# A change to a kernel

A Trainium2 kernel in raw Bass. Each change is traced through the code before it is run; then its result is given, and at the end why.

## The inputs

From the reference program:

~~~python
D_MODEL = 1024
BATCH = 1
SEQ = 256
DEPTH = 2
CHUNK = 64
Q_BLOCK = 128
MLA_HEADS = 8
Q_LORA = 384
KV_LORA = 256
QK_NOPE = 64
QK_ROPE = 32
V_HEAD = 64
ROPE_THETA = 10000.0
MLSTM_HEADS = 8
MLSTM_HEAD_DIM = 64
MLSTM_W = MLSTM_HEADS * MLSTM_HEAD_DIM
MLSTM_CONV = 4
D_FF = 2816
FFN_CONV = 3
MLA_W = MLA_HEADS * V_HEAD
IN_SIZES = (Q_LORA, KV_LORA, QK_ROPE,
            MLSTM_W, MLSTM_W, MLSTM_W, MLSTM_W,
            MLSTM_HEADS, MLSTM_HEADS,
            D_MODEL, D_MODEL)
IN_COLS = sum(IN_SIZES)
DEPTH_2 = 1
GRID_W = 64
CTX_LEN = 256
HEAD_DIM = D_MODEL // 16
A_HEADS = 4
B_HEADS = 4
C_HEADS = 8
A_WIDTH = A_HEADS * HEAD_DIM
B_WIDTH = B_HEADS * HEAD_DIM
C_WIDTH = C_HEADS * HEAD_DIM
MIX_WIDTH = A_WIDTH + B_WIDTH + C_WIDTH
HGRN_CHUNK = 16
HGRN_F_FLOOR = 1e-20
RWKV_W_RANK = 64
RWKV_A_RANK = 64
RWKV_G_RANK = 128
RWKV_LN_EPS = 64e-5
NA_WIN_ROWS = 8
NA_WIN_COLS = 16
NA_COL_BLOCK = 16
NA_KEY_COLS = NA_COL_BLOCK + NA_WIN_COLS
N_GROUPS = 4
D_EXPERT = 512
def setup_inputs(seed=0):
    out = dict(first_inputs(seed))
    for name, value in second_inputs(seed + 1).items():
        if name != "x":
            out[name + "_2"] = value
    return out
def setup_inputs(seed=0):
    import zlib
    import numpy as np
    out = dict(_drawn_inputs(seed))
    spreads = {}
    factors = {'norm_mix_w': 7.831,
     'q_norm_w': 8.0,
     'kv_norm_w': 8.0,
     'mlstm_conv_b': 23.409,
     'mlstm_head_norm_w': 8.0,
     'norm_ffn_w': 5.479,
     'ffn_conv_b': 5.765,
     'norm1_gain_2': 8.0,
     'norm2_gain_2': 40.008,
     'b_ada_2': 3.024,
     'hgrn_gn_gain_2': 64.0,
     'rwkv_w_up_2': 28.832,
     'rwkv_a0_2': 8.0,
     'rwkv_kk_scale_2': 200.0,
     'rwkv_k_a_2': 8.0,
     'rwkv_ln_gain_2': 200.0,
     'rwkv_ln_bias_2': 200.0,
     'na_q_gain_2': 64.0,
     'na_k_gain_2': 64.0,
     'na_rpb_2': 200.0,
     'b_router_group_2': 64.0,
     'b_router_expert_2': 64.0,
     'ctx_2': 4.313,
     'c_ctx_2': 6.004,
     'rwkv_w0_2': 8.0}
    for name, (base, spread) in spreads.items():
        noise = np.random.default_rng([zlib.crc32(name.encode()), seed]).standard_normal(out[name].shape)
        drawn = base * np.exp(spread * noise) if base else spread * noise
        out[name] = jnp.asarray(drawn.astype(out[name].dtype))
    for name, factor in factors.items():
        out[name] = (out[name] * factor).astype(out[name].dtype)
    return out
~~~

## The kernel

This version passes the check below. Parts that the changes do not touch are left out, as marked.

~~~python
from contextlib import ExitStack, contextmanager
import numpy as np
import concourse.bass as bass
from concourse import mybir
F32 = mybir.dt.float32
F32R = mybir.dt.float32r
I32 = mybir.dt.int32
ALU = mybir.AluOpType
ACT = mybir.ActivationFunctionType
AX_X = mybir.AxisListType.X
P = 128
DM = 1024
KD = DM // P
SEQ = 256
TT = SEQ // P
# ... lines 16 to 18 left out
Q_LORA, KV_LORA, ROPE = 384, 256, 32
# ... lines 20 to 31 left out
HD = 64
A_W = A_HEADS * HD
B_AT = 5 * A_W
B_PROJ = 3 * A_W + 4 * 64 + 128
B_TILES = B_PROJ // P
# ... lines 37 to 39 left out
GROUPS, PER_GROUP = 4, 8
EXPERTS = GROUPS * PER_GROUP
D_EXP = 512
RW_CHUNK = 64
NTOK = 2 * SEQ
# ... lines 45 to 50 left out
LEVELS = (1, 2, 4, 8, 16, 32, 64)
# ... lines 52 to 71 left out
        self.ps = ctx.enter_context(nc.psum_tensor("ps", [P, 8, 512], F32))
    def sb(self, mem, name, shape, dt=F32):
        self.tensors += 1
        return mem.enter_context(self.nc.sbuf_tensor(f"{name}_{self.tensors}", shape, dt))
# ... lines 76 to 80 left out
        before = self.spent
# ... lines 82 to 91 left out
def products(core, what, n, multiply, evacuate, on_scalar=None, banks=8):
# ... lines 93 to 134 left out
SLOT = KD * 512
STAGES = 2
def split_high(nc, high, x):
    return nc.scalar.activation(high, x, ACT.Copy)
def split_low(nc, low, x, high):
    return nc.vector.tensor_tensor(low, x, high.bitcast(F32), ALU.subtract)
# ... lines 141 to 145 left out
def linear(core, what, xT, w, chunks, evacuate, on_scalar=None, banks=8):
    nc = core.nc
    xT = xT[:, :, :]
    kt = w.shape[0] // P
# ... lines 150 to 153 left out
    before = [sum(len(pieces(i)) for i in range(j)) for j in range(len(chunks) + 1)]
    wv = w.rearrange("(k p) n -> p k n", p=P)
    units = []
    for j, (c0, width, tiles) in enumerate(chunks):
# ... lines 158 to 164 left out
        xs = [core.sb(mem, f"{what}_x{n}", [P, kt, tokens], F32R) for n in ("high", "low")]
        raw = core.sb(mem, f"{what}_w", [P, STAGES, size])
        parts = [core.sb(mem, f"{what}_w{n}", [P, STAGES, size], F32R) for n in ("high", "low")]
# ... lines 168 to 259 left out
        def _(sp):
            for dst, src in pairs:
                sp.dma_start(dst, src).then_inc(landed, 16)
            sp.wait_ge(landed, 16 * len(pairs))
def inverse_rms(core, what, parts, out, junk, width, eps=EPS):
# ... lines 265 to 282 left out
def head_inverse_rms(core, what, x, sq, out, tiles, heads, eps=EPS):
# ... lines 284 to 296 left out
        def _(act):
            act.wait_ge(meaned, 1)
            nc.scalar.activation(flat, flat, ACT.Sqrt).then_inc(rooted, 1)
# ... lines 300 to 305 left out
        def _(dve):
            nc.vector.tensor_scalar(xn[:, 0, :], x[:, 0, :], rstd[:, 0:1], None, ALU.mult).then_inc(scaled, 1)
        @block.scalar
        def _(act):
            nc.scalar.activation(xn[:, 1, :], x[:, 1, :], ACT.Copy, scale=rstd[:, 1:2]).then_inc(scaled, 1)
# ... lines 311 to 324 left out
        raw = core.sb(mem, f"{what}_w", [P, slots, KD, 512])
# ... lines 326 to 330 left out
            def _(act):
                nc.scalar.activation(c, c, ACT.Silu).then_inc(silu, 1)
            @block.sync
            def _(sp):
                for j in range(n):
                    if j >= slots:
                        sp.wait_ge(summed, 1 + max(i for i, job in enumerate(jobs) if job[0] == j - slots))
                    sp.dma_start(raw[:, j % slots], wv[:, :, j * 512:(j + 1) * 512]).then_inc(landed[j % slots], 16)
# ... lines 339 to 370 left out
        def _(dve):
            nc.vector.tensor_tensor(diag, ident.unsqueeze(1).to_broadcast([P, KD, P]),
                                    cols.unsqueeze(2).to_broadcast([P, KD, P]), ALU.mult).then_inc(made, 1)
# ... lines 374 to 384 left out
        def _(dve):
            nc.vector.scalar_tensor_tensor(out=out, in0=mod[:, at_scale:at_scale + KD, v], scalar=1.0, in1=norm,
                                           op0=ALU.add, op1=ALU.mult).then_inc(made, 1)
# ... lines 388 to 390 left out
    kt = keys // P
# ... lines 392 to 408 left out
        def _(dve):
            for i in range(n):
                nc.vector.tensor_reduce(top[:, i:i + 1], s[:, i, :], AX_X, ALU.max, negate=True).then_inc(topped, 1)
            dve.wait_ge(exped, n)
            nc.vector.reciprocal(total[:, :], total[:, :]).then_inc(summed, 1)
        @block.scalar
        def _(act):
            for i in range(n):
                act.wait_ge(topped, i + 1)
                nc.scalar.activation(s[:, i, :], s[:, i, :], ACT.Exp, bias=top[:, i:i + 1],
                                     accum_out=total[:, i:i + 1]).then_inc(exped, 1)
# ... lines 420 to 423 left out
    def turned(i, bank, eng, order):
        return copy(nc, eng, pT[:, i, :], bank[:, 0:keys])
# ... lines 426 to 437 left out
def turn_features(core, what, ident, src, tiles, yT, scale=None):
# ... lines 439 to 451 left out
    turns = core.sb(mem, "turns", [P, TT, n])
# ... lines 453 to 478 left out
        def _(act):
            act.wait_ge(reduced, 1)
            nc.scalar.activation(sin, sin, ACT.Sin).then_inc(done, 1)
            nc.scalar.activation(cos, cos, ACT.Sin).then_inc(done, 1)
# ... lines 483 to 491 left out
    nc, ident = core.nc, k["ident"]
# ... lines 493 to 508 left out
            def _(dve):
                for t in range(TT):
                    for j, (a, b) in enumerate(((0, Q_LORA), (Q_LORA, Q_LORA + KV_LORA))):
                        nc.vector.tensor_scalar(lat[:, t, a:b], lat[:, t, a:b], rs[:, 2 * j + t:2 * j + t + 1],
                                                None, ALU.mult).then_inc(scaled, 1)
# ... lines 514 to 544 left out
        def turned(h, bank, eng, order):
            return copy(nc, eng, qkT[:, h, :], bank[0:QK, :])
# ... lines 547 to 554 left out
    nc, ident = core.nc, k["ident"]
# ... lines 556 to 583 left out
            def _(act):
                for j in range(KD):
                    act.wait_ge(tile_done, j + 1)
                    nc.scalar.activation(conv[:, j, :], conv[:, j, :], ACT.Silu).then_inc(silu, 1)
# ... lines 588 to 625 left out
        def turned(i, bank, eng, order):
            return copy(nc, eng, (aT, floor)[i][:, :, :], bank[:, 0:2 * HEADS].rearrange("p (t h) -> p t h", t=TT))
# ... lines 628 to 697 left out
            def _(act):
                nc.scalar.activation(og, og, ACT.Sigmoid).then_inc(og_done, 1)
# ... lines 700 to 724 left out
                def _(pool):
                    nc.gpsimd.memset(qk[:, :, 0:3], 0.0).then_inc(pad_set, 1)
                    nc.gpsimd.memset(vx[:, :, :, HD:HD + 1], 1.0).then_inc(pad_set, 1)
                    pool.wait_ge(pad_set, 2)
                @block.sync
                def _(sp):
                    sp.dma_start(wg[:, :, :], layer_in("w_in").rearrange("(k p) n -> p k n", p=P)[
                        :, :, GATE_AT:BR_AT]).then_inc(gate_w, 16)
                    sp.wait_ge(gate_w, 16)
# ... lines 734 to 780 left out
        dst = x[:, t, j * 512:(j + 1) * 512]
# ... lines 782 to 784 left out
def ffn(core, layer_in, k, fv, hT, g_row, x):
# ... lines 786 to 791 left out
    with ExitStack() as mem:
        hid = [core.sb(mem, f"hid_{n}", [P, FF_TILES, SEQ], F32R) for n in ("high", "low")]
        with ExitStack() as inner:
            xs = [core.sb(inner, f"up_x{n}", [P, KD, SEQ], F32R) for n in ("high", "low")]
            raw = core.sb(inner, "up_w", [P, STAGES, KD, width])
            parts = [core.sb(inner, f"up_w{n}", [P, STAGES, KD, width], F32R) for n in ("high", "low")]
# ... lines 798 to 924 left out
        with ExitStack() as inner:
# ... lines 926 to 930 left out
            parts = [core.sb(inner, f"down_w{n}", [P, STAGES, kts, half], F32R) for n in ("high", "low")]
            cuts = ((0, 3, 8, 15, FF_TILES), (0, 8, 16, FF_TILES))
            chunks = [(c, k0, k1 - k0) for c in range(2) for k0, k1 in zip(cuts[c], cuts[c][1:])]
            with core.stage("down_multiplied", "down_chunk", "down_order", "down_high", "down_low",
# ... lines 935 to 964 left out
                def _(dve):
# ... lines 966 to 978 left out
                    for n, (c, k0, kn) in enumerate(chunks):
                        dve.wait_ge(high, n + 1)
# ... lines 981 to 1022 left out
                def _(dve):
                    for t in range(TT):
                        nc.vector.scalar_tensor_tensor(out=x[:, t, :], in0=x[:, t, :], scalar=rstd[:, t:t + 1],
                                                       in1=k["final"], op0=ALU.mult, op1=ALU.mult).then_inc(own, 1)
# ... lines 1027 to 1045 left out
def hgrn(core, I, k, fv, masks, hT, ycat):
    nc, ident = core.nc, k["ident"]
    with ExitStack() as mem:
# ... lines 1049 to 1082 left out
            def _(act):
                act.wait_ge(own, 1)
                nc.scalar.activation(lb[:, 1, :], lb[:, 0, :], ACT.Exp).then_inc(exped, 1)
        with core.stage("fg_order", "fg_sigmoid", "fg_bounded", "fg_order_s", "fg_logged", "fg_silu") as (
                block, own, sigmoid, bounded, own_s, logged, silu):
            @block.scalar
            def _(act):
# ... lines 1090 to 1094 left out
                nc.scalar.activation(g[:, :, :], g[:, :, :], ACT.Silu).then_inc(silu, 1)
# ... lines 1096 to 1243 left out
def rwkv(core, I, k, fv, masks, consts, hT, ycat):
    nc, ident = core.nc, k["ident"]
    with ExitStack() as mem:
        raw_space = core.sb(mem, "rw_raw", [P, B_TILES * 2 * (SEQ + 2)])
        raw = raw_space[:, :].rearrange("p (j s n) -> p j s n", j=B_TILES, s=2)
        with core.stage("rw_pad") as (block, pad):
            @block.vector
            def _(dve):
                nc.vector.memset(raw[:, :, :, 0:1], 0.0).then_inc(pad, 1)
                nc.vector.memset(raw[:, :, :, SEQ + 1:SEQ + 2], 0.0).then_inc(pad, 1)
# ... lines 1254 to 1257 left out
        X = core.sb(mem, "rw_x", [P, B_TILES, NTOK])
        up = core.sb(mem, "rw_up", [P, 3 * A_W])
# ... lines 1260 to 1262 left out
        S = core.sb(mem, "rw_state", [P, 2, 2, HD])
# ... lines 1264 to 1282 left out
            def _(act):
                act.wait_ge(mixed, 1)
                nc.scalar.activation(X[:, 6, :], X[:, 6, :], ACT.Tanh).then_inc(acted, 1)
                act.wait_ge(mixed, 2)
                nc.scalar.activation(X[:, 8, :], X[:, 8, :], ACT.Sigmoid).then_inc(acted, 1)
# ... lines 1288 to 1290 left out
        kt, rt, kh, ah, k2, a2 = (carve(2, 2, NTOK) for _ in range(6))
# ... lines 1292 to 1393 left out
        def turned(i, bank, eng, order):
            return copy(nc, eng, sources[i // NT4][1][:, i % NT4, :], bank[:, 0:A_W])
        products(core, "rw_turn", 5 * NT4, turn, turned, odd)
        low = Carver(space)
        M1 = low(2, NT4, 4, P)
        N_ = [low(NT4, 4, P)]
        low.at = (8 + 4 + 8) * NTOK
        T_ = low(2, NT4, 4, P)
# ... lines 1402 to 1404 left out
        G = Carver(flat(X[:, :, :]))(2, NT4, 4, P)
# ... lines 1406 to 1417 left out
        def matrix_out(i, bank, eng, order):
            d, t, kind, par = kinds[i]
            dst = (N_[d], M1[:, d], Rk[:, d], Ra[:, d])[kind][:, t if kind < 2 else t - 2]
            a, b = M_OFF["strict" if kind < 2 else "incl"]
            dst = dst.rearrange("p (hp par) t -> p par hp t", par=2)[:, par]
# ... lines 1423 to 1425 left out
        with core.stage("unit") as (block, unit):
            @block.vector
            def _(dve):
                for a in (G, T_):
                    nc.vector.tensor_copy(a.rearrange("p d t h c -> p (d t h) c"),
                                          ident.unsqueeze(1).to_broadcast([P, 32, P])).then_inc(unit, 1)
# ... lines 1432 to 1438 left out
            def _(dve):
                order = Order(dve, own)
                for i in range(2 * NT4):
                    masked(order, *divmod(i, NT4), LEVELS[0])
        for b in LEVELS[:-1]:
# ... lines 1444 to 1452 left out
            if b == 1:
                def first_level(i, bank, eng, order):
# ... lines 1455 to 1457 left out
                    dst = T_[:, d, t].rearrange("p h c -> p (h c)")
# ... lines 1459 to 1462 left out
            last = b == LEVELS[-2]
# ... lines 1464 to 1471 left out
            def second_out(i, bank, eng, order):
# ... lines 1473 to 1475 left out
                dst = (T_, G)[x][:, d, t].rearrange("p h c -> p (h c)")
                return nc.vector.tensor_tensor(dst, dst, bank, ALU.subtract)
            products(core, f"inv{b}_second", len(units), second, second_out)
        low = Carver(flat(P_))
# ... lines 1480 to 1512 left out
                def _(act):
                    act.wait_ge(meaned, 1)
                    nc.scalar.activation(st[:, 1], st[:, 1], ACT.Sqrt).then_inc(rooted, 1)
def rw_sequence(core, S, kt, rt, M1, G, Rk, Ra, vt, k2t, a2t, tot, y, low):
# ... lines 1517 to 1535 left out
    with core.stage(*[f"{n}{d}" for d in range(2) for n in names]) as (block, *sems):
# ... lines 1537 to 1542 left out
        def _(pe):
# ... lines 1544 to 1555 left out
            for n in range(steps):
# ... lines 1557 to 1579 left out
                for d in range(2):
                    c, tile, half = place(n, d)
# ... lines 1582 to 1600 left out
        def _(dve):
            def outputs(n, d):
                c, tile, half = place(n, d)
                dve.wait_ge(y_ready[d], n - 3)
                dst = y[half, d, tile - 2, :].rearrange("p (hp par v) -> p par hp v", par=2, v=HD)
# ... lines 1606 to 1609 left out
            for n in range(steps):
# ... lines 1611 to 1620 left out
                for d in range(2):
                    c, tile, half = place(n, d)
# ... lines 1623 to 1633 left out
def neighbourhood(core, I, k, consts, hT, ycat):
    nc, ident = core.nc, k["ident"]
    with ExitStack() as mem:
# ... lines 1637 to 1672 left out
        def turn(i, bank):
            src, tiles = (q, (0, 1)) if i < 4 else (kx, key_tiles)
# ... lines 1675 to 1677 left out
        def turned(i, bank, eng, order):
            return copy(nc, eng, qT[:, i, :] if i < 4 else kT[:, i - 4, :], bank[:, 0:SEQ if i < 4 else NTOK])
# ... lines 1680 to 1685 left out
TILES = GROUPS + 1
def router(core, I, k, hT, weights, tile_d, tile_i):
    nc = core.nc
    n = GROUPS + EXPERTS
    with ExitStack() as mem:
        w = core.sb(mem, "rt_w", [P, KD, n])
        lg = core.sb(mem, "rt_logits", [P, TT, n])
        place = core.sb(mem, "rt_place", [P, PER_GROUP])
        before = core.sb(mem, "rt_before", [P, P])
        a, b, c, e = (core.sb(mem, f"rt_{i}", [P, TT, PER_GROUP]) for i in "abce")
        pr = weights
# ... lines 1697 to 1703 stand in the diff
        def logit(t, bank):
            for kt in range(KD):
                mm = nc.tensor.matmul(bank[:, 0:n], hT[:, kt, t * P:(t + 1) * P], w[:, kt, :], start=(kt == 0),
                                      stop=(kt == KD - 1))
# ... lines 1708 to 1719 left out
        with core.stage("rt_order", "rt_shift", "rt_exp", "rt_place", "rt_grouped", "rt_ranked", "rt_over",
# ... lines 1721 to 1723 left out
            def _(pool):
                for i in range(PER_GROUP):
                    nc.gpsimd.memset(place[:, i:i + 1], float(i)).then_inc(placed, 1)
                pool.wait_ge(placed, PER_GROUP)
            @block.scalar
            def _(act):
                act.wait_ge(shifted, 1)
                nc.scalar.activation(a[:, :, 0:GROUPS], a[:, :, 0:GROUPS], ACT.Exp).then_inc(exped, 1)
                act.wait_ge(shifted, 2)
                nc.scalar.activation(pr[:, :, :], pr[:, :, :], ACT.Exp).then_inc(exped, 1)
# ... lines 1734 to 1748 left out
            def _(dve):
# ... lines 1750 to 1752 left out
                dve.wait_ge(placed, PER_GROUP)
                order(V.tensor_reduce(col[:, 0], g, AX_X, ALU.max))
                V.tensor_tensor(a[:, :, 0:GROUPS], g, wide(col[:, 0], GROUPS), ALU.subtract).then_inc(shifted, 1)
# ... lines 1756 to 1763 left out
                for gi in range(GROUPS):
                    src = lg[:, :, GROUPS + gi * PER_GROUP:GROUPS + (gi + 1) * PER_GROUP]
# ... lines 1766 to 1772 left out
                V.tensor_tensor(pr[:, :, :], e[:, :, :], wide(col[:, 4], PER_GROUP), ALU.subtract).then_inc(shifted, 1)
# ... lines 1774 to 1792 left out
                order(V.tensor_reduce(col[:, 6], a[:, :, 0:GROUPS], AX_X, ALU.add))
                order(V.tensor_scalar(col[:, 7], col[:, 6], float(P), None, ALU.is_ge))
                V.tensor_tensor(c[:, :, 0:GROUPS], group[:, :, :], wide(col[:, 7], GROUPS), ALU.mult).then_inc(over, 1)
                dve.wait_ge(totalled, 1)
                order(V.tensor_scalar(whole[:, 0:GROUPS], core.ps[:, 1, 0:GROUPS], 1.0, None, ALU.min))
                order(V.tensor_scalar(col[:, 5], col[:, 6], 1.0, None, ALU.add))
# ... lines 1799 to 1812 stand in the diff
                sp.dma_start(tile_d.rearrange("n p t -> p n t"), slot[:, :, :]).then_inc(stored, 16)
# ... lines 1814 to 1819 stand in the diff
    FT = D_EXP // P
    HALF = SLOT // 2
    KH = KD // 2
    plan = []
    for e in range(PER_GROUP):
        plan += [("gate", e), ("up", e)] + ([("down", e - 1)] if e else [])
# ... lines 1826 to 1832 stand in the diff
        key = core.sb(mem, "me_key", [P, TT])
        pick = core.sb(mem, "me_pick", [P, TT, P])
        pick_T = core.sb(mem, "me_pick_T", [P, SEQ])
        cw = core.sb(mem, "me_weight", [P, PER_GROUP])
        xs = [core.sb(mem, f"me_x{n}", [P, KD, P], F32R) for n in ("high", "low")]
        raw = core.sb(mem, "me_w", [P, RAW, SLOT])
        parts = [core.sb(mem, f"me_w{n}", [P, PARTS, HALF], F32R) for n in ("high", "low")]
        hidden = core.sb(mem, "me_hidden", [P, D_EXP])
        hid = [core.sb(mem, f"me_hid{n}", [P, FT, P], F32R) for n in ("high", "low")]
        landed = [mem.enter_context(nc.semaphore(f"expert_landed{i}")) for i in range(RAW)]
        load(core, "iota", [(iota[:, :], I["route"][:, P:2 * P])])
        def fetch(sp, u, group):
# ... lines 1845 to 1868 stand in the diff
                ins = nc.tensor.transpose(bank[:, n * P:(n + 1) * P],
                                          hT[:, KH * half + n, t * P:(t + 1) * P], k["ident"])
            return ins
        def turned(i, bank, eng, order):
            t, half = divmod(i, 2)
# ... lines 1874 to 1955 stand in the diff
                            for n in range(KH):
                                mm = split_product(nc, core.ps[:, int(kind == "up"), :],
# ... lines 1958 to 1968 stand in the diff
                                pe.wait_ge(hid_low, turns)
                            for f in range(FT):
# ... lines 1971 to 1991 stand in the diff
                        if e:
                            act.wait_ge(hid_turned, e)
                        nc.scalar.activation(hidden[:, :], core.ps[:, 0, :], ACT.Silu).then_inc(silu, 1)
                    def turned(e):
                        act.wait_ge(hid_turned, e + 1)
                        if e:
# ... lines 1998 to 2024 stand in the diff
                        nc.vector.scalar_tensor_tensor(out=hidden[:, :], in0=core.ps[:, 1, :], scalar=cw[:, e:e + 1],
                                                       in1=hidden[:, :], op0=ALU.mult, op1=ALU.mult)\
                            .then_inc(hid_done, 1)
                    def turned(e):
# ... lines 2029 to 2055 stand in the diff
    with ExitStack() as mem:
        fvt = core.sb(mem, "second_vectors", [P, n_cols])
        fv = {n: fvt[:, a:b] for n, (a, b) in S_OFF.items()}
        mod = core.sb(mem, "mod2", [P, 48, 2])
        gain = core.sb(mem, "gain2", [P, KD])
# ... lines 2061 to 2067 stand in the diff
        with ExitStack() as mix:
            ycat = core.sb(mix, "ycat", [P, TT, DM])
            with ExitStack() as inner:
# ... lines 2071 to 2098 left out
        y = core.sb(mem, "moe_y", [P, TT, DM])
        gains(core, "gain_ffn", mod, 0, fv["norm2"], gain[:, :], 4 * KD)
        norm_transposed(core, "norm_ffn", k["ident"], x, hT, 0, gain, mod[:, 3 * KD:4 * KD, 0], (rstd, y))
# ... lines 2102 to 2108 stand in the diff
            @block.vector
            def _(dve):
                order = Order(dve, own)
# ... lines 2112 to 2115 left out
def build(nc, I, out, second=True):
    with ExitStack() as ctx:
        core = Core(nc, ctx)
# ... lines 2119 to 2123 left out
        ident = core.sb(ctx, "ident", [P, P])
# ... lines 2125 to 2140 left out
                def _(pool):
                    nc.gpsimd.memset(ones[:, :], 1.0).then_inc(ones_set, 1)
                    pool.wait_ge(ones_set, 1)
# ... lines 2144 to 2152 left out
            def _(sp):
                sp.dma_start(out.rearrange("b (t p) d -> p (b t) d", p=P), x[:, :, :]).then_inc(stored, 16)
                sp.wait_ge(stored, 16)
# ... lines 2156 to 2162 left out
def constants():
    p, q = np.arange(P)[:, None], np.arange(P)[None, :]
    ident = (p == q).astype(np.float32)
# ... lines 2166 to 2178 left out
    half = ROPE // 2
# ... lines 2180 to 2244 left out
    I = {n: nc.dram_tensor(n, v.shape, mybir.dt.from_np(v.dtype), kind="ExternalInput").ap()
         for n, v in arrays.items()}
# ... lines 2247 to 2250 left out
~~~

## The check

Each version is built for the chip and then run in the instruction-level simulator with its race detector on. The run must end, and the outputs must be finite and agree with the reference within bounds. A version can fail by a data race, a semaphore race, a deadlock, NaN or inf, wrong values, a read of memory that it has not written, or a refusal by the build. The simulator fills memory that was never written with NaN and refuses most reads of bytes that still belong to an earlier tile.

## Change 1, to the kernel above

~~~diff
--- before.py
+++ after.py
@@ -1697,7 +1697,7 @@
         pick = [core.sb(mem, f"rt_pick{i}", [P, TT, PER_GROUP]) for i in range(2)]
         group = core.sb(mem, "rt_group", [P, TT, GROUPS])
         col = core.sb(mem, "rt_col", [P, 8, TT])
-        slot = core.sb(mem, "rt_slot", [P, TILES, TT])
+        slot = core.sb(mem, "rt_slot", [P, TILES + 1, TT])
         whole = core.sb(mem, "rt_whole", [P, 8])
         load(core, "router", [(w[:, :, :], I["router"].rearrange("(k p) n -> p k n", p=P)),
                               (before[:, :], I["route"][:, 0:P])])
@@ -1799,14 +1799,16 @@
                 for gi in range(GROUPS):
                     order(V.tensor_tensor(slot[:, gi, :], group[:, :, gi], col[:, 5], ALU.mult))
                 order(V.tensor_scalar(slot[:, 0:GROUPS], slot[:, 0:GROUPS], -1.0, None, ALU.add))
+                order(V.memset(slot[:, TILES], -1.0))
                 V.tensor_scalar(slot[:, GROUPS], col[:, 6], -float(P), None, ALU.add).then_inc(slotted, 1)
                 order(V.tensor_tensor(b[:, 0, 0:GROUPS], whole[:, 0:GROUPS], place[:, 0:GROUPS], ALU.mult))
                 order(V.tensor_copy(e[:, 0, 0:GROUPS], place[:, 0:GROUPS]))
                 order(V.tensor_reduce(e[:, 0, GROUPS:GROUPS + 1], b[:, 0, 0:GROUPS], AX_X, ALU.add))
-                order(V.tensor_reduce(e[:, 0, TILES:TILES + 1], whole[:, 0:GROUPS], AX_X, ALU.add))
-                order(V.tensor_scalar(e[:, 0, TILES:TILES + 1], e[:, 0, TILES:TILES + 1], float(GROUPS), None,
+                order(V.memset(e[:, 0, TILES:TILES + 1], 0.0))
+                order(V.tensor_reduce(e[:, 0, TILES + 1:TILES + 2], whole[:, 0:GROUPS], AX_X, ALU.add))
+                order(V.tensor_scalar(e[:, 0, TILES + 1:TILES + 2], e[:, 0, TILES + 1:TILES + 2], float(GROUPS), None,
                                       ALU.add))
-                order(V.tensor_copy(tile_i[:, :], e[:, 0, 0:TILES + 1]))
+                order(V.tensor_copy(tile_i[:, :], e[:, 0, 0:TILES + 2]))
             @block.sync
             def _(sp):
                 sp.wait_ge(slotted, 1)
@@ -1814,6 +1816,7 @@
                 sp.wait_ge(stored, 16)
 RAW = 4
 PARTS = 4
+AHEAD = 3
 def experts(core, I, k, hT, weights, tile_d, tile_i, y):
     nc = core.nc
     wg, wu, wd = (I[f"w_exp_{n}_2"].rearrange("(g e) a b -> g e a b", e=PER_GROUP) for n in ("gate", "up", "down"))
@@ -1826,7 +1829,10 @@
     plan.append(("down", PER_GROUP - 1))
     halves = [(u, h) for u in range(len(plan)) for h in range(2)]
     done = {(plan[u], h): i + 1 for i, (u, h) in enumerate(halves)}
-    assert len(plan) % RAW == 0 and len(halves) % PARTS == 0
+    n_halves = len(halves)
+    last = PER_GROUP - 1
+    assert len(plan) % RAW == 0 and n_halves % PARTS == 0
+    back_banks = (6, 7, 3, 2)
     with ExitStack() as mem:
         h_tok = core.sb(mem, "me_h", [P, TT, DM])
         iota = core.sb(mem, "me_iota", [P, P])
@@ -1845,24 +1851,57 @@
             kind, e = plan[u % len(plan)]
             w = dict(gate=wg, up=wu, down=wd)[kind]
             kt = FT if kind == "down" else KD
-            sp.dma_start(raw[:, u % RAW].rearrange("p (k n) -> p k n", k=kt),
-                         w[group, e].rearrange("(k p) n -> p k n", p=P)).then_inc(landed[u % RAW], 16)
-        def halved(u, h, which):
-            n = (2 * u + h) % PARTS
+            return sp.dma_start(raw[:, u % RAW].rearrange("p (k n) -> p k n", k=kt),
+                                w[group, e].rearrange("(k p) n -> p k n", p=P))
+        def halved(i, which):
+            u, h = halves[i % n_halves]
+            n = i % PARTS
             if plan[u][0] == "down":
                 return (raw[:, u % RAW].rearrange("p (k n) -> p k n", k=FT)[:, :, 512 * h:512 * (h + 1)],
                         parts[which][:, n].rearrange("p (k n) -> p k n", k=FT))
             return (raw[:, u % RAW].rearrange("p (k n) -> p k n", k=KD)[:, KH * h:KH * (h + 1), :],
                     parts[which][:, n].rearrange("p (k n) -> p k n", k=KH))
+        def choose():
+            return nc.vector.tensor_tensor(pick[:, :, :], iota[:, :].unsqueeze(1).to_broadcast([P, TT, P]),
+                                           key[:, :].unsqueeze(2).to_broadcast([P, TT, P]), ALU.is_equal)
+        def gather(gathered):
+            for i in range(2):
+                for n in range(KH):
+                    kt = KH * i + n
+                    for t in range(TT):
+                        mm = nc.tensor.matmul(core.ps[:, 6 + i, n * P:(n + 1) * P],
+                                              h_tok[:, t, kt * P:(kt + 1) * P], pick[:, t, :],
+                                              start=(t == 0), stop=(t == TT - 1))
+                mm.then_inc(gathered, 1)
+            for t in range(TT):
+                mm = nc.tensor.matmul(core.ps[:, 3, 0:PER_GROUP], pick[:, t, :], weights[:, t, :],
+                                      start=(t == 0), stop=(t == TT - 1))
+            mm.then_inc(gathered, 1)
+        def token_high(i):
+            return split_high(nc, xs[0][:, KH * i:KH * (i + 1), :],
+                              core.ps[:, 6 + i, :].rearrange("p (k n) -> p k n", k=KH))
+        def token_low(i):
+            return split_low(nc, xs[1][:, KH * i:KH * (i + 1), :],
+                             core.ps[:, 6 + i, :].rearrange("p (k n) -> p k n", k=KH),
+                             xs[0][:, KH * i:KH * (i + 1), :])
+        def back_product(j):
+            n, t = divmod(j, TT)
+            return nc.tensor.matmul(core.ps[:, back_banks[j], :], pick_T[:, t * P:(t + 1) * P],
+                                    yg[:, 512 * n:512 * (n + 1)], start=True, stop=True)
+        def add_back(j):
+            n, t = divmod(j, TT)
+            dst = y[:, t, 512 * n:512 * (n + 1)]
+            return nc.vector.tensor_tensor(dst, core.ps[:, back_banks[j], :], dst, ALU.add)
         with core.stage("me_zero") as (block, zeroed):
             @block.vector
             def _(dve):
                 nc.vector.memset(y, 0.0).then_inc(zeroed, 1)
+                nc.vector.memset(pick_T[:, :], 0.0).then_inc(zeroed, 1)
             @block.sync
             def _(sp):
                 for u in range(RAW):
                     sp.sem_clear(landed[u])
-                    fetch(sp, u, 0)
+                    fetch(sp, u, 0).then_inc(landed[u], 16)
         def turn(i, bank):
             t, half = divmod(i, 2)
             for n in range(KH):
@@ -1874,82 +1913,76 @@
             return copy(nc, eng, h_tok[:, t, 512 * half:512 * (half + 1)], bank)
         products(core, "me_turn", 2 * TT, turn, turned, odd)
         yg = hT[:, 0:KH, :].rearrange("p k n -> p (k n)")
+        with core.stage("m0_key", "m0_picked", "m0_gathered", "m0_high", "m0_low", "m0_copied") as (
+                block, key_here, picked, gathered, high, low, copied):
+            @block.sync
+            def _(sp):
+                sp.dma_start(key[:, :], tile_d[0]).then_inc(key_here, 16)
+            @block.tensor
+            def _(pe):
+                pe.wait_ge(picked, 1)
+                gather(gathered)
+            @block.scalar
+            def _(act):
+                for i in range(AHEAD):
+                    if halves[i][1] == 0:
+                        act.wait_ge(landed[halves[i][0]], 16)
+                    src, dst = halved(i, 0)
+                    split_high(nc, dst, src).then_inc(high, 1)
+                for i in range(2):
+                    act.wait_ge(gathered, i + 1)
+                    token_high(i).then_inc(high, 1)
+            @block.vector
+            def _(dve):
+                dve.wait_ge(key_here, 16)
+                choose().then_inc(picked, 1)
+                for bank in (4, 5):
+                    nc.vector.memset(core.ps[:, bank, :], 0.0).then_inc(copied, 1)
+                for i in range(AHEAD):
+                    dve.wait_ge(high, i + 1)
+                    src, dst = halved(i, 1)
+                    split_low(nc, dst, src, halved(i, 0)[1]).then_inc(low, 1)
+                for i in range(2):
+                    dve.wait_ge(high, AHEAD + i + 1)
+                    token_low(i).then_inc(low, 1)
+                dve.wait_ge(gathered, 3)
+                nc.vector.tensor_copy(cw[:, :], core.ps[:, 3, 0:PER_GROUP]).then_inc(copied, 1)
         core.settle()
-        tiles = nc.values_load(tile_i[0:1, TILES:TILES + 1], min_val=GROUPS, max_val=TILES)
+        tiles = nc.values_load(tile_i[0:1, TILES + 1:TILES + 2], min_val=GROUPS, max_val=TILES)
         with nc.Fori(0, tiles, 1) as tile:
-            with core.stage("mg_key", "mg_picked", "mg_gathered", "mg_high", "mg_low", "mg_copied") as (
-                    block, key_here, picked, gathered, high, low, copied):
-                @block.sync
-                def _(sp):
-                    sp.dma_start(key[:, :], tile_d[tile]).then_inc(key_here, 16)
-                @block.vector
-                def _(dve):
-                    dve.wait_ge(key_here, 16)
-                    nc.vector.tensor_tensor(pick[:, :, :], iota[:, :].unsqueeze(1).to_broadcast([P, TT, P]),
-                                            key[:, :].unsqueeze(2).to_broadcast([P, TT, P]), ALU.is_equal)\
-                        .then_inc(picked, 1)
-                    for i in range(2):
-                        dve.wait_ge(high, i + 1)
-                        split_low(nc, xs[1][:, KH * i:KH * (i + 1), :],
-                                  core.ps[:, i, :].rearrange("p (k n) -> p k n", k=KH),
-                                  xs[0][:, KH * i:KH * (i + 1), :]).then_inc(low, 1)
-                    dve.wait_ge(gathered, 4)
-                    nc.vector.tensor_copy(cw[:, :], core.ps[:, 3, 0:PER_GROUP]).then_inc(copied, 1)
-                @block.tensor
-                def _(pe):
-                    pe.wait_ge(picked, 1)
-                    for i in range(2):
-                        for n in range(KH):
-                            kt = KH * i + n
-                            for t in range(TT):
-                                mm = nc.tensor.matmul(core.ps[:, i, n * P:(n + 1) * P],
-                                                      h_tok[:, t, kt * P:(kt + 1) * P], pick[:, t, :],
-                                                      start=(t == 0), stop=(t == TT - 1))
-                        mm.then_inc(gathered, 1)
-                    for t in range(TT):
-                        mm = nc.tensor.transpose(core.ps[:, 2, t * P:(t + 1) * P], pick[:, t, :], k["ident"])
-                    mm.then_inc(gathered, 1)
-                    for t in range(TT):
-                        mm = nc.tensor.matmul(core.ps[:, 3, 0:PER_GROUP], pick[:, t, :], weights[:, t, :],
-                                              start=(t == 0), stop=(t == TT - 1))
-                    mm.then_inc(gathered, 1)
-                @block.scalar
-                def _(act):
-                    for i in range(2):
-                        act.wait_ge(gathered, i + 1)
-                        split_high(nc, xs[0][:, KH * i:KH * (i + 1), :],
-                                   core.ps[:, i, :].rearrange("p (k n) -> p k n", k=KH)).then_inc(high, 1)
-                    act.wait_ge(gathered, 3)
-                    nc.scalar.activation(pick_T[:, :], core.ps[:, 2, 0:SEQ], ACT.Copy).then_inc(copied, 1)
             with core.stage("me_high", "me_low", "me_half", "me_silu", "me_hidden", "me_turned", "me_hid_high",
-                            "me_hid_low", "me_summed", "me_back", "me_added") as (
-                    block, high, low, half_done, silu, hid_done, hid_turned, hid_high, hid_low, summed, back, added):
+                            "me_hid_low", "me_summed", "me_back", "me_added", "me_pick_turned", "me_pick_copied",
+                            "me_key_here", "me_picked", "me_gathered", "me_token_high", "me_token_low",
+                            "me_next0", "me_next1") as (
+                    block, high, low, half_done, silu, hid_done, hid_turned, hid_high, hid_low, summed, back, added,
+                    pick_turned, pick_copied, key_here, picked, gathered, token_highs, token_lows, *next_landed):
                 @block.sync
                 def _(sp):
                     group = sp.value_load(tile_i[0:1, bass.ds(tile, 1)], min_val=0, max_val=GROUPS - 1)
+                    after = sp.value_load(tile_i[0:1, bass.ds(tile + 1, 1)], min_val=0, max_val=GROUPS - 1)
+                    sp.dma_start(key[:, :], tile_d[tile + 1]).then_inc(key_here, 16)
                     for u in range(RAW, len(plan)):
-                        sp.wait_ge(low, 2 * (u - RAW) + 2)
-                        fetch(sp, u, group)
-                    with sp.If(tile + 1 < tiles):
-                        group = sp.value_load(tile_i[0:1, bass.ds(tile + 1, 1)], min_val=0, max_val=GROUPS - 1)
-                        for u in range(len(plan), len(plan) + RAW):
-                            sp.wait_ge(low, 2 * (u - RAW) + 2)
-                            sp.sem_clear(landed[u % RAW])
-                            fetch(sp, u, group)
-                    sp.end_ifs()
+                        if 2 * (u - RAW) + 2 > AHEAD:
+                            sp.wait_ge(low, 2 * (u - RAW) + 2 - AHEAD)
+                        fetch(sp, u, group).then_inc(landed[u % RAW], 16)
+                    for u in range(len(plan), len(plan) + RAW):
+                        sp.wait_ge(low, 2 * (u - RAW) + 2 - AHEAD)
+                        sp.sem_clear(landed[u % RAW])
+                        fetch(sp, u, after).then_inc(next_landed[u % RAW] if u % RAW < 2 else landed[u % RAW], 16)
                 @block.tensor
                 def _(pe):
                     for i, (u, h) in enumerate(halves):
                         kind, e = plan[u]
-                        pe.wait_ge(low, i + 1)
-                        w = [halved(u, h, which)[1] for which in range(2)]
+                        if i >= AHEAD:
+                            pe.wait_ge(low, i + 1 - AHEAD)
+                        w = [halved(i, which)[1] for which in range(2)]
                         if kind == "down":
                             if h == 0:
                                 pe.wait_ge(hid_low, e + 1)
                             for f in range(FT):
                                 mm = split_product(nc, core.ps[:, 4 + h, :], [a[:, f, :] for a in hid],
                                                    [a[:, f, :] for a in w], e == 0 and f == 0,
-                                                   e == PER_GROUP - 1 and f == FT - 1)
+                                                   e == last and f == FT - 1)
                         else:
                             if h == 0 and e:
                                 pe.wait_ge(silu if kind == "gate" else hid_done, e)
@@ -1958,11 +1991,21 @@
                                                    [a[:, KH * h + n, :] for a in xs], [a[:, n, :] for a in w],
                                                    h == 0 and n == 0, h == 1 and n == KH - 1)
                         mm.then_inc(half_done, 1)
+                        if (kind, h, e) == ("gate", 1, 0):
+                            pe.wait_ge(summed, 2)
+                            for j in range(4):
+                                back_product(j).then_inc(back, 1)
+                        if (kind, h, e) == ("up", 1, 0):
+                            pe.wait_ge(added, 1)
+                            for t in range(TT):
+                                mm = nc.tensor.transpose(core.ps[:, 6, t * P:(t + 1) * P], pick[:, t, :], k["ident"])
+                            mm.then_inc(pick_turned, 1)
+                            pe.wait_ge(added, 4)
                         turns = None
                         if (kind, h) == ("gate", 1) and e:
                             turns = e - 1
-                        if (kind, h, e) == ("down", 1, PER_GROUP - 2):
-                            turns = PER_GROUP - 1
+                        if (kind, h, e) == ("down", 1, last - 1):
+                            turns = last
                         if turns is not None:
                             pe.wait_ge(hid_done, turns + 1)
                             if turns:
@@ -1971,21 +2014,21 @@
                                 mm = nc.tensor.transpose(core.ps[:, 2, f * P:(f + 1) * P],
                                                          hidden[:, f * P:(f + 1) * P], k["ident"])
                             mm.then_inc(hid_turned, 1)
-                    for n in range(2):
-                        pe.wait_ge(summed, n + 1)
-                        for t in range(TT):
-                            nc.tensor.matmul(core.ps[:, 2 * n + t, :], pick_T[:, t * P:(t + 1) * P],
-                                             yg[:, 512 * n:512 * (n + 1)], start=True, stop=True).then_inc(back, 1)
-                AHEAD = 3
+                        if (kind, h, e) == ("up", 1, last):
+                            pe.wait_ge(picked, 1)
+                            pe.wait_ge(pick_copied, 1)
+                            gather(gathered)
                 @block.scalar
                 def _(act):
                     def split(i):
-                        u, h = halves[i]
-                        if h == 0:
-                            act.wait_ge(landed[u % RAW], 16 * (u // RAW + 1))
+                        u, h = halves[i % n_halves]
+                        if h == 0 and i >= n_halves:
+                            act.wait_ge(next_landed[u], 16)
+                        elif h == 0:
+                            act.wait_ge(landed[u % RAW], 16 * (u // RAW + (u % RAW >= 2)))
                         if i >= PARTS:
                             act.wait_ge(half_done, i - PARTS + 1)
-                        src, dst = halved(u, h, 0)
+                        src, dst = halved(i, 0)
                         split_high(nc, dst, src).then_inc(high, 1)
                     def gated(e):
                         act.wait_ge(half_done, done[("gate", e), 1])
@@ -1998,27 +2041,29 @@
                             act.wait_ge(half_done, done[("down", e - 1), 1])
                         split_high(nc, hid[0][:, :, :], core.ps[:, 2, :].rearrange("p (f n) -> p f n", f=FT))\
                             .then_inc(hid_high, 1)
-                    for i in range(AHEAD):
-                        split(i)
+                    nc.scalar.activation(yg[:, 0:512], core.ps[:, 4, :], ACT.Copy).then_inc(summed, 1)
                     for i, (u, h) in enumerate(halves):
-                        if i + AHEAD < len(halves):
-                            split(i + AHEAD)
+                        split(i + AHEAD)
                         kind, e = plan[u]
                         if (kind, h) == ("gate", 1):
                             if e:
                                 turned(e - 1)
                             gated(e)
-                        if (kind, h, e) == ("down", 1, PER_GROUP - 2):
-                            turned(PER_GROUP - 1)
-                    act.wait_ge(half_done, done[("down", PER_GROUP - 1), 0])
-                    nc.scalar.activation(yg[:, 0:512], core.ps[:, 4, :], ACT.Copy).then_inc(summed, 1)
+                        if (kind, h, e) == ("up", 1, 0):
+                            act.wait_ge(pick_turned, 1)
+                            nc.scalar.activation(pick_T[:, :], core.ps[:, 6, 0:SEQ], ACT.Copy).then_inc(pick_copied, 1)
+                        if (kind, h, e) == ("down", 0, last - 1):
+                            for half in range(2):
+                                act.wait_ge(gathered, half + 1)
+                                token_high(half).then_inc(token_highs, 1)
+                        if (kind, h, e) == ("down", 1, last - 1):
+                            turned(last)
                 @block.vector
                 def _(dve):
                     def split(i):
-                        u, h = halves[i]
-                        dve.wait_ge(high, i + 1)
-                        src, dst = halved(u, h, 1)
-                        split_low(nc, dst, src, halved(u, h, 0)[1]).then_inc(low, 1)
+                        dve.wait_ge(high, i + 1 - AHEAD)
+                        src, dst = halved(i, 1)
+                        split_low(nc, dst, src, halved(i, 0)[1]).then_inc(low, 1)
                     def multiplied(e):
                         dve.wait_ge(half_done, done[("up", e), 1])
                         dve.wait_ge(silu, e + 1)
@@ -2029,27 +2074,50 @@
                         dve.wait_ge(hid_high, e + 1)
                         split_low(nc, hid[1][:, :, :], core.ps[:, 2, :].rearrange("p (f n) -> p f n", f=FT),
                                   hid[0][:, :, :]).then_inc(hid_low, 1)
-                    for i in range(AHEAD):
-                        split(i)
+                    nc.vector.tensor_copy(yg[:, 512:], core.ps[:, 5, :]).then_inc(summed, 1)
                     for i, (u, h) in enumerate(halves):
-                        if i + AHEAD < len(halves):
-                            split(i + AHEAD)
+                        split(i + AHEAD)
                         kind, e = plan[u]
+                        if (kind, h, e) == ("gate", 1, 0):
+                            for j in range(4):
+                                dve.wait_ge(back, j + 1)
+                                add_back(j).then_inc(added, 1)
                         if (kind, h) == ("up", 1):
                             multiplied(e)
                         if (kind, h) == ("gate", 1) and e:
                             turned(e - 1)
-                        if (kind, h, e) == ("down", 1, PER_GROUP - 2):
-                            turned(PER_GROUP - 1)
-                    dve.wait_ge(half_done, done[("down", PER_GROUP - 1), 1])
-                    dve.wait_ge(summed, 1)
-                    nc.vector.tensor_copy(yg[:, 512:], core.ps[:, 5, :]).then_inc(summed, 1)
-                    for n in range(2):
-                        for t in range(TT):
-                            dve.wait_ge(back, 2 * n + t + 1)
-                            dst = y[:, t, 512 * n:512 * (n + 1)]
-                            nc.vector.tensor_tensor(dst, core.ps[:, 2 * n + t, :], dst, ALU.add).then_inc(added, 1)
+                        if (kind, h, e) == ("up", 1, 2):
+                            dve.wait_ge(key_here, 16)
+                            dve.wait_ge(pick_turned, 1)
+                            choose().then_inc(picked, 1)
+                        if (kind, h, e) == ("down", 0, last - 1):
+                            for half in range(2):
+                                dve.wait_ge(token_highs, half + 1)
+                                token_low(half).then_inc(token_lows, 1)
+                            dve.wait_ge(gathered, 3)
+                            nc.vector.tensor_copy(cw[:, :], core.ps[:, 3, 0:PER_GROUP]).then_inc(token_lows, 1)
+                        if (kind, h, e) == ("down", 1, last - 1):
+                            turned(last)
             core.settle()
+        with core.stage("mz_summed", "mz_back", "mz_added") as (block, summed, back, added):
+            @block.scalar
+            def _(act):
+                nc.scalar.activation(yg[:, 0:512], core.ps[:, 4, :], ACT.Copy).then_inc(summed, 1)
+            @block.sync
+            def _(sp):
+                for u in range(2, RAW):
+                    sp.wait_ge(landed[u], 16)
+            @block.tensor
+            def _(pe):
+                pe.wait_ge(summed, 2)
+                for j in range(4):
+                    back_product(j).then_inc(back, 1)
+            @block.vector
+            def _(dve):
+                nc.vector.tensor_copy(yg[:, 512:], core.ps[:, 5, :]).then_inc(summed, 1)
+                for j in range(4):
+                    dve.wait_ge(back, j + 1)
+                    add_back(j).then_inc(added, 1)
 def second_block(core, I, k, x):
     nc = core.nc
     S_OFF, n_cols = offsets(S_COLS)
@@ -2061,7 +2129,7 @@
         g_row = core.sb(mem, "g_row2", [P, DM])
         rstd = core.sb(mem, "rstd2", [P, TT])
         k = dict(k)
-        tile_d = nc.dram_tensor("tile_slots", [TILES, P, TT], F32).ap()
+        tile_d = nc.dram_tensor("tile_slots", [TILES + 1, P, TT], F32).ap()
         load(core, "second", [(fvt[:, :], I["second_vectors"])])
         modulation(core, "ada2", I["w_ada_2"], fv["c"].rearrange("p (v k) -> p v k", v=2), fv["ada_b"],
                    mod[:, :, :], k["ones"], [6 * DM, 2 * DM])
@@ -2102,7 +2170,7 @@
         spread_rows(core, "g2", k["ident"], k["ones"], mod[:, 5 * KD:6 * KD, 0],
                     y[:, 0, :].rearrange("p (k f) -> p k f", k=KD), g_row)
         weights = core.sb(mem, "moe_weights", [P, TT, PER_GROUP])
-        tile_i = core.sb(mem, "moe_tiles", [P, TILES + 1], I32)
+        tile_i = core.sb(mem, "moe_tiles", [P, TILES + 2], I32)
         router(core, I, k, hT, weights, tile_d, tile_i)
         experts(core, I, k, hT, weights, tile_d, tile_i, y[:, :, :])
         with core.stage("last_order") as (block, own):
~~~

### Trace

1. The diff, in order.
   - Router: `slot` grows to 6 columns; `memset(slot[:, TILES], -1.0)`; `e` column 5 becomes 0.0, column 6 the tile count; 7 entries are copied to `tile_i`.
   - `AHEAD = 3`, `n_halves`, `last`, `back_banks = (6, 7, 3, 2)`.
   - `fetch` returns the DMA; `halved` takes a running index; helpers for gather, token split, back product and add.
   - `me_zero` also zeroes `pick_T`, and fetches units 0..3 onto `landed[0..3]`.
   - New stage `m0_*`: first key, pick, gather (banks 6, 7, 3), zero banks 4, 5, split halves 0..2.
   - Loop: the gather stage is removed. The expert stage starts by adding back the previous tile, fetches key and weights for the next, and uses `next_landed[0..1]`.
   - New tail stage `mz_*`; `tile_d` has 6 rows, `tile_i` 7 columns.

2. Router bounds. `e` is `[P, TT, 8]`, so columns 0..6 fit. Columns 0..3 are 0..3, 4 is the overflow group, 5 is zero, 6 is the sum plus 4. `tile_i` is `[P, 7]`. With 5 tiles the last trip reads `tile_i[5]` = 0 and `tile_d[5]` = -1, both written. The new memset precedes the `slotted` increment with its own `order`. Both sides of the store have 6 rows. Closed.

3. Plan by hand. u0 gate0, u1 up0, u2 gate1, u3 up1, u4 down0, and so on to u20 gate7, u21 up7, u22 down6, u23 down7. There are 24 units and 48 halves; both divide by 4, so `i % PARTS` and `u % RAW` agree across tiles.

4. `m0` stage. ACT waits `landed[0]` at 16 for i=0 and `landed[1]` at 16 for i=2, giving `high` 1..3, then 4 and 5 for tokens. DVE waits `high` 1..3 then `AHEAD + i + 1` = 4, 5. PE writes banks 6 and 7 in turn, each `gathered` increment sitting on the last matmul of its bank; bank 3 is read after `gathered` 3. Banks 4 and 5 are touched by DVE alone. No collision, and `cw` and `xs` are filled before the loop.

5. First-trip add-back. `yg` takes zeros from banks 4 and 5, `pick_T` is zero, and the products go to 6, 7, 3, 2 after `summed` 2. `y` was set to zero. Is `hT` still needed when `yg` overwrites it? Its printed reader in `experts` is `me_turn`, which precedes. Adding zeros is harmless and finite.

6. PSUM reuse in the loop. PE waits `added` 1 before transposing `pick` into bank 6, then `added` 4 before going on, so banks 2 and 3 are free before the hidden transpose and the gather. Bank 6 is gathered into after `pick_copied`. Down of expert 0 starts banks 4 and 5 at i=8, after `summed` 2. `choose` waits `pick_turned`; the next gather waits `picked`. ACT overwrites `xs` after `gathered`, which follows up7 on PE; matmuls complete in program order by the Trainium skill's TensorE page. Closed.

7. Deadlock. Trip 0: ACT splits half 3 with no `half_done` wait, and DVE follows. Trip 1: ACT splits half 4 on `half_done` 1; PE needs `summed` 2, given at the top by both. Trip 3: ACT waits `pick_turned`, which needs `added` 1 from DVE's trip 1. Trip 44: ACT waits `gathered`, issued after i=43; `picked` came from DVE's trip for up2. Trip 45: `split(48)` waits `half_done` 45, and PE i=44 needs `hid_low` 7 from gate7. DVE makes 48 `low` increments and SP's last wait is 2·23+2-3 = 45. No cycle.

8. Weight semaphores on a later tile. SP clears `landed[0]` and fetches onto `next_landed[0]`, so the tile starts with `landed[0]` = 0, `landed[1]` = 0, and `landed[2]` = `landed[3]` = 16 once landed. ACT waits `16 * (u // RAW + (u % RAW >= 2))`: u=2 waits 16, u=4 waits 16, u=5 waits 16, u=6 waits 32. Each equals the count after that unit's own DMA. Consistent.

9. The same formula on tile 0. `me_zero` runs `fetch(sp, u, 0).then_inc(landed[u], 16)` for u=0..3, so `landed[0]` and `landed[1]` are 16, not 0. Does anything clear them before the loop? The printed `m0` sync block only loads `key`. The body of `core.settle()` is left out, but the version before kept the same `me_zero` increments across `core.settle()` and then waited `16 * (u // RAW + 1)`; the new code needs `landed[2]` at 16 across it too. A settle that cleared them would stop both. They therefore enter tile 0 at 16.

10. Following tile 0. SP at u=4: `2 * (u - RAW) + 2` = 2, not above 3, so the fetch into `raw[:, 0]` is issued with no wait on `low` and raises `landed[0]` from 16 towards 32. ACT reaches `split(8)` at trip 5, which is u=4, h=0: it waits `landed[0]` at 16·(1+0) = 16, already met by unit 0. Its other wait, `half_done` 5, concerns PE reading old parts, which has no link to this DMA. ACT then reads `raw[:, 0]` while the DMA may still be writing it, and DVE reads the same bytes behind `high`. Nothing orders the DMA's writes with those reads.

11. Does another wait supply the order? DVE's `high` chain and PE's `low` chain both begin at ACT. `key_here` belongs to a different DMA, and the skill's DMA page says completion is not FIFO per issuing engine. No. `landed[1]` is equally one behind: u=5 waits 16, already present.

12. A middle trip: u=8 is fetched after `low` 7, which can come before u=4 has landed, so two DMAs share `landed[0]`; ACT waits 32 for u=8, which is 16 + 16 from u=4. The last: u=20 waits 80, met by u=16's completion, and the `sem_clear(landed[0])` at u=24 after `low` 39 is not ordered after u=20's increments. This is a semaphore race too, but it comes later than the access in step 10.

13. Remaining: the tail stage waits `landed[2]` and `landed[3]` at 16, matching the final fetches; `next_landed` was waited at i=48 and 50. Banks 4 and 5 still hold the last tile's sum. Closed.

14. Weighing. The unordered read of `raw[:, 0]` at half 8 of the first tile is present on every schedule, since the wait value was already reached. It comes before the clear race of step 12; wrong values would need an unlucky timing and come after the detector. The forecast is a data race on the weight buffer between the fetch of unit 4 and its splits, with a semaphore race on `landed[0]` as the nearest alternative.

Verdict before the run: it fails with a data race (chance of passing: 5 in 100).

### Result

The version failed with a data race.

~~~text
RaceCondition: Single-core race (core 0)
READ(me_w_198) without proper synchronization with prior op WRITE(me_w_198) that updates expert_landed0 to 32, but this READ only waited on expert_landed0 >= 16 since its last clear or decrement (10 increments before that are not counted). The prior op is SDMA packets on HWDGE queue of SP (qSPDynamicHW) engines 0,1,2,3,4,5,6,7,8,9,10,11,12,13,14,15 (#237 on engine 0).
Prior Instruction I-13621 :  SP DMACopy out=[dt.float32@me_w_198_set:[[16384, 128], [1024, 4], [1, 1024]], R64[SP_bcreg0_lo:SP_bcreg0_hi]] in=[dt.float32@w_exp_down_2_set:R[SP_tmp_13619][[1024, 128], [131072, 4], [1, 1024]], R64[SP_bcreg0_lo:SP_bcreg0_hi]] queue=qSPDynamicHW mode=Copy oob_is_err=True cce_op=AluOpType.bypass single_packet=False ant_dge_precooked=True  update:S[expert_landed0]+=16
Current Instruction I-14449 : ACT Activation wait:S[me_half_136]>=5 out=[dt.float32r@me_whigh_199_set:[[8192, 128], [1, 2048]]] in=[dt.float32@me_w_198_set:[[16384, 128], [1024, 4], [1, 512]], 0, 1, 0] func=ActivationFunctionType.Copy  update:S[me_high_136]++1
~~~

## Trying a fix

Steps 9 to 11 found it: the message's `expert_landed0` at 32 is unit 4's `w_exp_down_2` fetch on top of unit 0's 16, and the wait for 16 with `me_half_136` at 5 is `split(8)`. Tile 0 must start with `landed[0]` and `landed[1]` at 0, as later tiles do.

~~~diff
--- before.py
+++ after.py
@@ -1919,4 +1919,7 @@
             def _(sp):
                 sp.dma_start(key[:, :], tile_d[0]).then_inc(key_here, 16)
+                sp.wait_ge(high, AHEAD)
+                for u in range(2):
+                    sp.sem_clear(landed[u])
             @block.tensor
             def _(pe):
~~~

The third `high` follows ACT's waits on `landed[0]` and `landed[1]`, so both clears come after those waits and the increments they counted. Tile 0 then waits 16 for units 4 and 5, up to 80 for units 20 and 21, and the clears at units 24 and 25 fall in order. `landed[2]` and `landed[3]` keep their 16. No memory or semaphore is added. The risk is a later fault that the run stopped before reaching, or a left-out stage detail. Chance of passing: 87 in 100.

The patched version failed with a data race.

~~~text
RaceCondition: Single-core race (core 0)
WRITE(me_weight_195) without proper synchronization with prior op READ(me_weight_195) which is DVE instruction #2185, but this WRITE is only synchronized with DVE instructions through #2180.
Prior Instruction I-14745 : DVE TensorScalarPtr wait:S[me_silu_136]>=8 out=[dt.float32@me_hidden_201_set:[[512, 128], [1, 512]]] in=[dt.float32@ps_set+512:[[4096, 128], [1, 512]], dt.float32@me_weight_195_set+7:[[8, 128], [1, 1]], dt.float32@me_hidden_201_set:[[512, 128], [1, 512]]] op0=AluOpType.mult reverse0=False op1=AluOpType.mult reverse1=False apply_transpose=False is_tensor_scalar_addr=False is_scalar_tensor_tensor=True is_tensor_tensor_scan=False negate_second_output=False  update:S[me_hidden_136]++1
[cut]
~~~

### A second try, on top of the first

The first fault is gone: the semaphore wait on `landed[0]` no longer appears, and a fault that it hid now shows. The message, cut after its prior instruction, names a read of `me_weight_195_set+7` by the DVE instruction that waits `me_silu_136` at 8. That is `multiplied(7)`, run at `("up", 1, last)`, which uses `cw[:, 7:8]` as pointer scalar. The write is likely the `tensor_copy` into `cw` that the change put at `("down", 0, last - 1)`, one trip later on the same engine. Its wait for `gathered` 3 follows matmuls that never waited for that read, so DVE is ordered only through #2180. The repair can wait for `hid_done` at `last + 1`, the increment of `multiplied(7)`, just before the copy. In `m0` nothing has read `cw`, so no wait is missing there.

~~~diff
--- before.py
+++ after.py
@@ -2099,4 +2099,5 @@
                                 token_low(half).then_inc(token_lows, 1)
                             dve.wait_ge(gathered, 3)
+                            dve.wait_ge(hid_done, last + 1)
                             nc.vector.tensor_copy(cw[:, :], core.ps[:, 3, 0:PER_GROUP]).then_inc(token_lows, 1)
                         if (kind, h, e) == ("down", 1, last - 1):
~~~

`multiplied` raises `hid_done` once per expert, so 8 is reached exactly when the last read of `cw` ends. DVE issues that instruction a trip before the wait, and its own needs, `silu` 8 and the half of up7, do not depend on the copy, so no deadlock arises. The new DVE writes to `xs[1]`, `pick` and `y` follow PE or ACT waits or touch separate columns. A later fault in the clears or the tail stage remains possible. Chance of passing: 86 in 100.

The patched version passed the check.

The pass confirms the two patches together: the first alone failed at the second fault, the second was not run alone, and the patched version was not run on a chip. The patch cures both faults. `landed[0]` and `landed[1]` enter tile 0 at 0, and `hid_done` orders the `cw` copy. The whole prefetch stays. That the flagged write was this copy rested on the printed lines; the pass fits it. No further place to mend shows.

## Why change 1 failed

The deciding rule is in the Trainium skill's DMA page: data has landed only when the transfer's full increment has arrived. A count that an earlier transfer had already reached says nothing of a later one. Before the change `16 * (u // RAW + 1)` counted the opening fetch on every tile.

The second fault has its own rule: in the check, VectorE's queue order does not order one compute instruction's write after an earlier one's read. Before the change the `cw` copy stood in an earlier stage than the products.

On a chip the unpatched change can split weights that have not landed; that was not run. For the second fault no wrong value on a chip is shown: VectorE's queue is in order, and three other DVE instructions, `split(47)` and the two `token_low`, stand between `multiplied(7)` and the copy. The wait on `hid_done` is shown to be needed only by the check.

The trace in hindsight. The forecast was right. Step 10 decided it, with step 9 giving the entry value 16, and the result settles step 9's doubt about the left-out `core.settle()`: the 16 survives it. Step 12's clear race came from the same offset. In the patched version u=20 waits 80, reached only with its own DMA (u=4, 8, 12, 16, 20), so it is gone; no run reported it on its own. The trace did not examine the `cw` copy against the read in `multiplied(7)`, so step 13, which closes what remained, closed too much. The first try's run reported that read against a later write of `cw` as a race of its own, hidden until `landed[0]` was mended.

To carry over. When prefetch for the next loop trip moves to another semaphore and the wait formula drops a term, recount each semaphore's value on entry to the first trip as well as a later one. The loop must be entered with the counts that the formula assumes. When a write moves into the stage that reads the old value, look for what orders it after the last read; this check asks for a wait or an explicit drain even between two VectorE compute instructions.
